# A change to a kernel

A Trainium2 kernel in raw Bass. Each change is traced through the code before it is run; then its result is given, and at the end why.

## The inputs

From the reference program:

~~~python
D_MODEL = 1024
BATCH = 1
SEQ = 256
DEPTH = 2
HEAD_DIM = 64
NSA_HEADS = 8
NSA_KV_GROUPS = 2
NSA_HPG = NSA_HEADS // NSA_KV_GROUPS
CMP_LEN = 32
CMP_STRIDE = 16
CMP_HIDDEN = 256
SEL_BLOCK = 64
SEL_TOPK = 16
WINDOW = 512
NSA_QBLOCK = 64
FORCE_BONUS = 1e4
GLA_HEADS = 4
GLA_DK = 32
GLA_DV = 64
GLA_RANK = 16
GLA_TAU = 16.0
GLA_CHUNK = 64
SG_GROUPS = 4
SG_CH = 64
SG_CHUNK = 128
NSA_W = NSA_HEADS * HEAD_DIM
GLA_W = GLA_HEADS * GLA_DV
SG_W = SG_GROUPS * SG_CH
D_MIX = NSA_W + GLA_W + SG_W
KV_W = NSA_KV_GROUPS * HEAD_DIM
IN_SIZES = (NSA_W, KV_W, KV_W, KV_W, KV_W, KV_W, KV_W, NSA_HEADS * 3,
            GLA_HEADS * GLA_DK, GLA_HEADS * GLA_DK, GLA_W, GLA_RANK, GLA_W, 2 * SG_W)
D_IN = sum(IN_SIZES)
D_FF = -(-8 * D_MODEL // (3 * 256)) * 256
ROPE_THETA = 10000.0
NORM_EPS = 1e-6
DEPTH_2 = 1
BLOCK = 128
DIL_PATTERNS = ((128, 1), (512, 4), (2048, 16))
N_DIL_GROUPS = 3
DIL_HEADS_PER_GROUP = 8
DIL_HEADS = N_DIL_GROUPS * DIL_HEADS_PER_GROUP
TOP_K = 2
def setup_inputs(seed=0):
    out = dict(first_inputs(seed))
    for name, value in second_inputs(seed + 1).items():
        if name != "x":
            out[name + "_2"] = value
    return out
def setup_inputs(seed=0):
    import zlib
    import numpy as np
    out = dict(_drawn_inputs(seed))
    spreads = {}
    factors = {'cmp_pos_k': 4.859,
     'gla_b_up': 2.996,
     'gla_norm': 4.083,
     'sg_ln_g': 3.592,
     'sg_ln_b': 5.397,
     'b_group_2': 4.279,
     'b_router_2': 3.219}
    for name, (base, spread) in spreads.items():
        noise = np.random.default_rng([zlib.crc32(name.encode()), seed]).standard_normal(out[name].shape)
        drawn = base * np.exp(spread * noise) if base else spread * noise
        out[name] = __import__('jax').numpy.asarray(drawn.astype(out[name].dtype))
    for name, factor in factors.items():
        out[name] = (out[name] * factor).astype(out[name].dtype)
    return out
~~~

## The kernel

This version passes the check below. Parts that the changes do not touch are left out, as marked.

~~~python
from contextlib import ExitStack
import numpy as np
import concourse.bass as bass
from concourse import mybir
F32 = mybir.dt.float32
F32R = mybir.dt.float32r
U8 = mybir.dt.uint8
I32 = mybir.dt.int32
ACT = mybir.ActivationFunctionType
ALU = mybir.AluOpType
AX = mybir.AxisListType.X
P = 128
# ... lines 13 to 16 left out
LAYERS = 2
PW = 2048
CW = PW // KC
SLOTS = 3
ARENA = 15960
# ... lines 22 to 35 left out
LEVELS = [64, 32, 16, 8, 4, 2, 1]
# ... lines 37 to 50 left out
BASE2 = LAYERS * PIECES1
MOE0 = BASE2 + P_MOE
# ... lines 53 to 58 left out
PIECES = MOE0 + EP * WORK
SPLIT_AT = 1088
assert WORK % 4 == 3
assert SEQ <= 2 * CAP and UPE == 2 and MOE0 % SLOTS == 2 and EP % SLOTS == 0
# ... lines 63 to 75 left out
CC, CC_W = columns(CC_SIZES)
# ... lines 77 to 119 left out
def build_program(nc, a):
    ctx = ExitStack()
    with ctx:
        def sb(name, shape, dt=F32):
            return ctx.enter_context(nc.sbuf_tensor(name, shape, dt))
        def sem(name):
            return ctx.enter_context(nc.semaphore(name))
# ... lines 127 to 135 left out
        cc = sb("cc", [P, CC_W])
        masks = sb("masks", [P, (len(LEVELS) + 1) * P], U8)
# ... lines 138 to 145 left out
        with nc.sbuf_tensor("arena", [P, ARENA], F32) as arena:
            pass
        with nc.sbuf_tensor("expert_r", [P, EXPERT_R], F32R) as expert_r:
            pass
        bank = [ctx.enter_context(nc.psum_tensor(f"bank{b}", [P, 512], F32)) for b in range(8)]
        def const(name):
            at, n = CC[name]
            return cc[:, at:at + n]
# ... lines 154 to 158 left out
        def place(n, start=None):
# ... lines 160 to 162 left out
            return arena[:, s:s + n]
# ... lines 164 to 179 left out
        route_t = tiny(64)
# ... lines 181 to 191 left out
        AT = arena[:, at_[0] - 1536:at_[0]].rearrange("p (b n) -> p b n", b=3)
        hid = place(2 * CMP_HIDDEN).rearrange("p (k n) -> p k n", k=2)
        gq, gk = arena[:, at_[0] - 512:at_[0] - 256], arena[:, at_[0] - 256:at_[0]]
# ... lines 195 to 222 left out
        sig = arena[:, 0:4096].rearrange("p (t c) -> p t c", t=TT)
        mixed = arena[:, 4096:6144].rearrange("p (t c) -> p t c", t=TT)
        mtmp = arena[:, 6144:6656]
# ... lines 226 to 239 left out
        slot_gate = place(TT * 2 * PAIRS).rearrange("p (t s) -> p t s", t=TT)
        slot_place = place(TT * 2 * PAIRS).rearrange("p (t s) -> p t s", t=TT)
        chosen, placed, mtmp2 = (place(TT * NE).rearrange("p (t e) -> p t e", t=TT) for _ in range(3))
        over, over_rank, over_hot, over_tmp = (place(NE) for _ in range(4))
        counts = place(3 * NE + P)
        from_one = counts[:, 3 * NE:3 * NE + P]
        extra_f = place(EXTRA)
        nat_hi = xT_hi[:, :, :].rearrange("p c t -> p (c t)").rearrange("p (t d) -> p t d", t=TT)
        nat_lo = xT_lo[:, :, :].rearrange("p c t -> p (c t)").rearrange("p (t d) -> p t d", t=TT)
        hid_hi = aux_r[:, 0:512].rearrange("p (c j) -> p c j", c=4)
        hid_lo = aux_r[:, 512:1024].rearrange("p (c j) -> p c j", c=4)
        gate_of = tiny(1)
        landed = [sem(f"raw_landed{s}") for s in range(SLOTS)]
        hi_ready, lo_ready = sem("weight_hi_ready"), sem("weight_lo_ready")
        lo_tail_ready = sem("weight_lo_tail_ready")
        released = sem("weight_slot_released")
        bank_filled = [sem(f"bank_filled{b}") for b in range(8)]
# ... lines 257 to 263 stand in the diff
        silu_ready, act_f_ready, act_hi_ready, act_ready = (
            sem("silu_ready"), sem("act_f32_ready"), sem("act_hi_ready"), sem("act_ready"))
        gate_sum = sem("scores_masked")
        out_done = sem("output_stored")
        pick_ready, xg_f_ready, xg_hi_ready, xg_ready = (
            sem("pick_ready"), sem("tokens_f32_ready"), sem("tokens_hi_ready"), sem("tokens_ready"))
        hid_f_ready, hid_hi_ready, hid_ready = (
            sem("hidden_f32_ready"), sem("hidden_hi_ready"), sem("hidden_split"))
        y_hi_ready = sem("slot_output_hi_ready")
        once_sems = {}
        def once(name):
            if name not in once_sems:
                once_sems[name] = sem(name)
            return once_sems[name]
        def piece(l, i):
            return l * PIECES1 + i
        def use_of(l, name):
            second = isinstance(l, int) and l == LAYERS
# ... lines 282 to 297 left out
        def wait_piece(eng, idx):
            eng.wait_ge(released, idx + SLOTS + 1)
        acts_per_layer = 12
        def moe_piece(s, j):
            return MOE0 + EP * s - 2 + j
        def is_last(s):
            return isinstance(s, int) and s == WORK - 1
        def use_tokens(s, part):
            if isinstance(s, int) and s < 0:
# ... lines 307 to 318 left out
        def moe_empty(eng, use):
            b, n = use
            eng.wait_ge(bank_emptied[b], LAYERS * USED1[b] + USE2[f"moe{b}"][1] + n + 1)
            return bank[b]
        def moe_emptied(eng, use):
            b, n = use
            eng.wait_ge(bank_emptied[b], LAYERS * USED1[b] + USE2[f"moe{b}"][1] + n + 2)
        def moe_filled(eng, b, s, hidden=False):
            if b == 6:
                n = s
            elif isinstance(s, int) and s < 0:
# ... lines 330 to 334 left out
            eng.wait_ge(bank_filled[b], LAYERS * FILLED1[b] + USE2[f"moe{b}"][2] + n + 1)
# ... lines 336 to 356 left out
                for m in range(4):
                    h = swa_head(u, m)
                    par, g = h % 2, h // (SWAH // SWAKV)
                    out.append((slice(64 * par, 64 * par + 64), qTs, h // 2, kTs, 0 if par == g else 1,
                                vs, g * HD, (h % 8) * HD))
            return out
        def sums_at(l, u, k):
            if not (isinstance(l, int) and l == LAYERS):
                return u // 2 * 16 + (k // 4) * 8 + u % 2 + 2 * (k % 4)
            if u < 8:
                return k * 8 + u
            return 16 * (u // 2 - 3) + (k // 4) * 8 + u % 2 + 2 * (k % 4)
        def xs_at(g):
            return 4 + 2 * (g % 2) if g < 2 else 2 * (g - 2)
        block = ctx.enter_context(nc.Block())
        @block.sync
        def _(sp):
# ... lines 374 to 384 stand in the diff
            rounds = MOE0 // SLOTS
            with sp.Fori(1, rounds) as r:
                for s in range(SLOTS):
                    sp.wait_ge(lo_ready, r * SLOTS + s - SLOTS + 1)
                    load(r * SLOTS + s, s)
            for idx in range(rounds * SLOTS, MOE0):
                sp.wait_ge(lo_ready, idx - SLOTS + 1)
                load(idx, idx % SLOTS)
            def load_expert(step, j, e, n, head=False):
                idx = moe_piece(step, j)
                at = sp.snap(MOE0 + EP * e + n)
                sp.wait_ge(lo_ready, idx - SLOTS + 1)
                if not head:
                    sp.wait_ge(lo_tail_ready, idx - SLOTS + 1)
                sp.dma_start(raw[:, j % SLOTS, :], a["stream"][bass.ds(at, 1)]
                             .rearrange("a p n -> (a p) n")).then_inc(landed[j % SLOTS], 16)
# ... lines 401 to 409 left out
            with sp.Fori(1, NE) as e:
                load_step(e, e, e - 1)
            sp.wait_ge(once("extra_ids_ready"), 1)
            before = NE - 1
            for o in range(EXTRA):
                e = sp.value_load(extra_ids[0:1, o:o + 1], min_val=0, max_val=NE - 1)
# ... lines 416 to 419 left out
            sp.wait_ge(once("output_ready"), 2)
            sp.dma_start(a["out"].rearrange("(t p) d -> p t d", p=P), nat[:, :, :]).then_inc(out_done, 16)
            sp.wait_ge(out_done, 16)
        @block.gpsimd
        def _(pool):
            def lower(idx, s, n=PW):
                pool.wait_ge(hi_ready, idx + 1)
                pool.tensor_tensor(w_lo[:, s, 0:n], raw[:, s, 0:n], w_hi[:, s, 0:n].bitcast(F32),
                                   ALU.subtract).then_inc(lo_ready, 1)
            rounds = MOE0 // SLOTS
# ... lines 430 to 432 left out
            for idx in range(rounds * SLOTS, (rounds + 1) * SLOTS):
                lower(idx, idx % SLOTS, PW if idx < MOE0 else SPLIT_AT)
# ... lines 435 to 437 left out
            for idx in range(PIECES // SLOTS * SLOTS, PIECES):
                lower(idx, idx % SLOTS, SPLIT_AT)
        @block.tensor
        def _(pe):
            pe.sem_inc(released, SLOTS)
            for b in range(8):
                pe.sem_inc(bank_emptied[b], 1)
# ... lines 445 to 448 left out
            def weights(idx, s):
                pe.wait_ge(lo_ready, idx + 1)
# ... lines 451 to 464 left out
            def cols_piece(idx, s, out, parts=2, release=True, l=None, after=None):
                w = weights(idx, s)
# ... lines 467 to 524 left out
            def ffn(l, base, nunits):
                def gate_up(u, which, idx, s, after=None):
# ... lines 527 to 529 left out
                    cols_piece(idx, s, bank[b], l=l, after=after)
                def down(u, first, last, idx, s):
# ... lines 532 to 534 left out
                    w = weights(idx, s)
                    pe.wait_ge(act_ready, l * UNITS1 + u + 1)
                    for b in range(4):
                        t, half = b // 2, b % 2
                        for c in range(2):
                            o = c * D + half * 512
                            ins = three(bank[b][:, :],
                                        (a_hi[:, c, t * P:(t + 1) * P], a_lo[:, c, t * P:(t + 1) * P]),
                                        (w[0][:, o:o + 512], w[1][:, o:o + 512]),
                                        first and c == 0, last and c == 1)
                    ins.then_inc(released, 1)
                def unit(u, first=False):
                    i = base + 3 * u
                    s = lambda d: (base + d) % SLOTS
                    gate_up(u, 0, l * PIECES1 + i - 1, s(-1))
                    down(u - 1, first, False, l * PIECES1 + i, s(0))
                    gate_up(u, 1, l * PIECES1 + i + 1, s(1))
                gate_up(0, 0, l * PIECES1 + base, base % SLOTS, after=8)
                gate_up(0, 1, l * PIECES1 + base + 1, (base + 1) % SLOTS)
                unit(1, True)
# ... lines 555 to 561 stand in the diff
                out = wait_empty(pe, l, "small")
                for t in range(TT):
                    for k in range(KC):
                        if t == 0 and k % 2 == 0:
                            acts(l, k // 2 + 1)
                        n = GATES + RANK
                        o = LC["w_small"][0] + k * n
                        ins = pe.matmul(out[:, t * n:(t + 1) * n], xT[:, k, t * P:(t + 1) * P], lc[:, o:o + n],
                                        start=k == 0, stop=k == KC - 1)
                fill(l, "small", ins)
                rows_piece(l, P_GQK, "z0")
                rows_piece(l, P_GV, "z1")
                pe.wait_ge(once("small_ready"), l + 1)
                out = wait_empty(pe, l, "aT")
                for t in range(TT):
                    ins = pe.transpose(out[0:RANK, t * P:(t + 1) * P], zs[:, t, GATES:GATES + RANK], ident)
                fill(l, "aT", ins)
# ... lines 579 to 588 left out
                for n in range(N_CROSS):
# ... lines 590 to 592 left out
                    for j in range(4):
                        lev = 4 * lg + j
                        if lev < len(LEVELS):
# ... lines 596 to 721 left out
            l = LAYERS
            pe.wait_ge(normed, 2 * LAYERS + 1)
# ... lines 724 to 779 left out
            pe.wait_ge(normed, 2 * LAYERS + 2)
# ... lines 781 to 799 left out
            def expert_weights(step, j):
                idx = moe_piece(step, j)
                pe.wait_ge(lo_ready, idx + 1)
                pe.wait_ge(lo_tail_ready, idx + 1)
# ... lines 804 to 850 left out
            def turn(s, par, odd):
# ... lines 852 to 854 left out
                for t in range(TT):
                    g_ = slot_gate[:, t, s:s + 1] if isinstance(s, int) else slot_gate[:, t, bass.ds(s, 1)]
# ... lines 857 to 865 left out
            def step_(s, pair, par, odd, first=False, last=False):
# ... lines 867 to 874 left out
                if not first:
                    put_back(s - 1, first=isinstance(s, int) and s == 1)
# ... lines 877 to 885 left out
                    step_(4 * r + (2 + i), 2 * r + (1 + i // 2), 1 - i // 2, i % 2)
            step_(WORK - 1, PAIRS - 1, (PAIRS - 1) % 2, 0, last=True)
            down_slot(WORK - 1, WORK, 0)
            put_back(WORK - 1, last=True).then_inc(once("experts_done"), 1)
        @block.scalar
        def _(act):
            step = [0]
            def then(ins):
                step[0] += 1
                ins.then_inc(act_step, 1)
                act.wait_ge(act_step, step[0])
            def upper(idx, s, landed_round):
                act.wait_ge(landed[s], 16 * landed_round)
                act.wait_ge(released, idx + 1)
                act.activation(w_hi[:, s, :], raw[:, s, :], ACT.Copy).then_inc(hi_ready, 1)
            def ahead(l, i):
                j = i + SLOTS
                upper(piece(l, j), j % SLOTS, l * (PIECES1 // SLOTS) + j // SLOTS + 1)
            def norm(l, n):
                act.wait_ge(x_ready, (l * 2 if not isinstance(l, int) else 2 * LAYERS) + n + 1)
                for t in range(TT):
                    ins = act.activation(nat[:, t, :], x[:, t, :], ACT.Square, accum_out=sumsq[:, t:t + 1])
                then(ins)
                act.activation(rms[:, 0:TT], sumsq[:, 0:TT], ACT.Sqrt, bias=eps_t[:, 0:1],
                               scale=1.0 / D).then_inc(rms_ready, 1)
            def split_hi(l, names, n0, dst=None):
                for g, name in enumerate(names):
                    wait_emptied(act, l, name)
                    d = xT_hi[:, 2 * g:2 * g + 2, :] if dst is None else dst[:, g * 512:(g + 1) * 512]
                    s_ = xT[:, 2 * g:2 * g + 2, :]
                    if dst is not None:
                        s_ = s_.rearrange("p c t -> p (c t)")
                    act.activation(d, s_, ACT.Copy).then_inc(acts_hi, 1)
                act.wait_ge(acts_hi, l * acts_per_layer + n0 + len(names))
            def soft(l, u, n, S, joint, sink=None, total=4):
                act.wait_ge(negmax_ready, l * 4 + u + 1)
                par = u % 2
                if joint:
                    spans = [(0, n * P, 0, 0), (512, n * SEQ, 4, 1)]
# ... lines 925 to 933 left out
            def pT_evac(l, u, n, dst, waits):
# ... lines 935 to 943 left out
                act.sem_inc(pT_ready, 1)
            def ffn(l, base, nunits):
                def gated(u):
                    if not (isinstance(u, int) and u == 0):
# ... lines 948 to 958 left out
                    gated(u)
                    more(u, -1)
                    more(u, 0)
                    hidden(u)
                    more(u, 1)
                wait_piece(act, l * PIECES1 + base)
                gated(0)
                more(0, 0)
                hidden(0)
                more(0, 1)
                unit(1)
                with act.Fori(2, nunits) as u:
                    unit(u)
                more(nunits, -1)
            def load_layer(l):
                for dst, src in ((lc[:, :], a["lc"]), (w_up[:, :], a["w_up"])):
# ... lines 975 to 987 stand in the diff
                act.wait_ge(once("small_ready"), l + 1)
                act.activation(gates.rearrange("p (t c) -> p t c", t=TT), zs[:, :, 0:GATES],
                               ACT.Sigmoid).then_inc(once("nsa_gates_ready"), 1)
                act.wait_ge(once("nsa_gates_ready"), l + 1)
                act.wait_ge(once("gabs_ready"), l + 1)
                then(act.activation(gabs, gabs, ACT.Exp, scale=-1.0))
                act.activation(gabs, gabs, ACT.Ln, bias=1.0).then_inc(once("gln_ready"), 1)
                act.wait_ge(once("gln_ready"), l + 1)
                ahead(l, 2)
                wait_emptied(act, l, "z2")
                act.activation(z[:, :, Z_GR:Z_GR + 256], z[:, :, Z_GR:Z_GR + 256],
                               ACT.Silu).then_inc(once("silu_r_ready"), 1)
                act.wait_ge(once("silu_r_ready"), l + 1)
                ahead(l, 3)
                act.wait_ge(once("dist_ready"), l + 1)
                act.activation(QE, QE, ACT.Exp, scale=-1.0 / TAU).then_inc(once("decay_ready"), 1)
# ... lines 1004 to 1029 left out
                act.sem_inc(once("qT_ready"), 1)
# ... lines 1031 to 1065 left out
                act.sem_inc(once("hcT_ready"), 1)
                wait_filled(act, l, "o0_1")
                pT_evac(l, 2, 4, pT, None)
                soft(l, 3, 4, Sb, False)
                act.wait_ge(pv_done, l * 2 + 2)
                pT_evac(l, 3, 4, pT, None)
                act.wait_ge(once("cmp_shifted"), l + 1)
                act.activation(cS, cS, ACT.Exp).then_inc(once("cmp_exp_ready"), 1)
                act.wait_ge(once("cmp_exp_ready"), l + 1)
                src = wait_filled(act, l, "cpT")
                act.activation(cpT[:, :, :].rearrange("p c n -> p (c n)"), src[:, :],
                               ACT.Copy).then_inc(bank_emptied[3], 1)
                wait_emptied(act, l, "cpT")
                act.sem_inc(once("cpT_ready"), 1)
                split_hi(l, [f"oT{g}" for g in range(4)], 4)
                for i in range(4):
                    ahead(l, P_OUT + i)
# ... lines 1083 to 1092 stand in the diff
            for i in range(P_GATE):
                ahead(l, i)
            for u in range(12):
                n = 3 if u < 8 else 4
                soft(l, u, n, Sb2, u < 8)
                if u >= 8:
                    q = (u - 8) % 4
                    act.wait_ge(once("sink_diff"), u - 7)
                    act.activation(sink_e[:, q * 8:q * 8 + 8], sink_e[:, q * 8:q * 8 + 8],
                                   ACT.Exp).then_inc(once("sink_exp"), 1)
                    act.wait_ge(once("sink_exp"), u - 7)
                if u > 0:
                    if u - 1 in (7, 9):
                        wait_filled(act, l, {7: "o0_1", 9: "o1_1"}[u - 1])
                    else:
                        act.wait_ge(pv_done, LAYERS * 2 + len([v for v in range(u) if v not in (7, 9, 11)]))
                pT_evac(l, u, n, pT2, None)
# ... lines 1110 to 1128 left out
            norm(l, 2)
            act.wait_ge(normed, 2 * LAYERS + 2)
# ... lines 1131 to 1137 left out
            def upper_next(s, j):
                idx = moe_piece(s, j)
                round_ = (MOE0 - 2 + j + SLOTS) // SLOTS + 1 + EP // SLOTS * s
                act.wait_ge(landed[j % SLOTS], 16 * round_)
                act.wait_ge(released, idx + SLOTS + 1)
# ... lines 1143 to 1190 left out
            turned(WORK - 1)
            hidden_hi(WORK - 1)
            output_hi(WORK - 1, WORK, 1)
            norm(l, 3)
        @block.vector
        def _(dve):
            step = [0]
            def then(ins):
                step[0] += 1
                ins.then_inc(dve_step, 1)
                dve.wait_ge(dve_step, step[0])
            def tt(out, a_, b_, op):
                return dve.tensor_tensor(out, a_, b_, op)
            def bc(ap, axis, n):
                v = ap.unsqueeze(axis)
                shape = list(v.shape)
                shape[axis] = n
                return v.broadcast_to(shape)
            def norm(l, n, src_scaled=None):
                dve.wait_ge(rms_ready, (l * 2 if not isinstance(l, int) else 2 * LAYERS) + n + 1)
                then(dve.reciprocal(rstd, rms))
                for t in range(TT):
                    ins = dve.tensor_scalar(nat[:, t, :], x[:, t, :], rstd[:, t:t + 1], None, ALU.mult)
                    if t == 0:
                        then(ins)
                return ins
            def split(l, names, gain, n0, hi=None, lo=None, at=None):
                total = len(names)
                base = l * acts_per_layer + n0
                def lower(g):
                    dve.wait_ge(acts_hi, base + g + 1)
                    c = 2 * g if at is None else at(g)
                    s_ = xT[:, c:c + 2, :]
                    if hi is None:
                        h_, l_ = xT_hi[:, 2 * g:2 * g + 2, :], xT_lo[:, 2 * g:2 * g + 2, :]
                    else:
                        h_, l_ = hi(g), lo(g)
                        s_ = s_.rearrange("p c t -> p (c t)")
                    tt(l_, s_, h_.bitcast(F32), ALU.subtract).then_inc(acts_ready, 1)
# ... lines 1230 to 1303 left out
            def residual(l, names, i0):
# ... lines 1305 to 1312 left out
                dve.sem_inc(x_ready, 1)
            def ffn(l, base, nunits):
                def unit(u):
                    dve.wait_ge(bank_emptied[4], l * USED1[4] + USE1["gate0"][1] + u + 2)
                    wait_piece(dve, l * PIECES1 + base + 3 * u + 1)
                    if not (isinstance(u, int) and u == 0):
# ... lines 1319 to 1321 left out
                    dve.sem_inc(act_f_ready, 1)
# ... lines 1323 to 1326 left out
                unit(1)
                with dve.Fori(2, nunits) as u:
                    unit(u)
                add_output(l, lambda: wait_piece(dve, l * PIECES1 + base + 3 * nunits - 1))
            def add_output(l, done):
                done()
                for b in range(4):
                    t, half = b // 2, b % 2
                    xs_ = x[:, t, half * 512:(half + 1) * 512]
                    empty(l, f"acc{b}", tt(xs_, bank[b][:, :], xs_, ALU.add))
                    wait_emptied(dve, l, f"acc{b}")
                for b in range(4):
                    wait_emptied(dve, l, f"acc{b}")
                dve.sem_inc(x_ready, 1)
            dve.sem_inc(lo_tail_ready, MOE0)
            then(dve.memset(eps_t, EPS))
            dve.memset(ones, 1.0).then_inc(once("eps_ready"), 1)
# ... lines 1344 to 1352 stand in the diff
                norm(l, 0).then_inc(normed, 1)
                dve.wait_ge(layer_in, l * 48 + 48)
                split(l, [f"hT{g}" for g in range(4)], layer_const("attn_g"), 0)
                then(tt(swm.rearrange("p (g i) -> p g i", g=4),
                        layer_const("sg_w").rearrange("p (g i) -> p g i", g=4), bc(const("tri"), 1, 4), ALU.mult))
                src = wait_filled(dve, l, "small")
                empty(l, "small", dve.tensor_copy(
                    zs[:, :, :], src[:, 0:TT * (GATES + RANK)].rearrange("p (t c) -> p t c", t=TT)))
                wait_emptied(dve, l, "small")
                wait_emptied(dve, l, "small")
                dve.sem_inc(once("small_ready"), 1)
                evac_z(l, 0, "z0")
                evac_z(l, 1, "z1")
                src = wait_filled(dve, l, "aT")
                empty(l, "aT", dve.tensor_copy(aT[0:RANK, :], src[0:RANK, 0:SEQ]))
                wait_emptied(dve, l, "aT")
                wait_emptied(dve, l, "aT")
                dve.sem_inc(once("aT_ready"), 1)
# ... lines 1371 to 1385 left out
                for n, s in enumerate([P] + LEVELS):
# ... lines 1387 to 1401 left out
                for n in range(N_CROSS):
# ... lines 1403 to 1405 left out
                    for j in range(4):
                        lev = 4 * lg + j
                        ins = dve.copy_predicated(AT[:, t, h * P:(h + 1) * P], masks[:, lev * P:(lev + 1) * P],
# ... lines 1409 to 1419 left out
                dve.sem_inc(once("gla_scores_ready"), 1)
# ... lines 1421 to 1494 left out
                dve.sem_inc(once("kT_ready"), 1)
# ... lines 1496 to 1526 left out
                dve.sem_inc(bank_emptied[USE1["cT"][0]], 1)
                block_low(1)
                nsa_mask(l, 1)
                def hidden(w_, name, i):
# ... lines 1531 to 1534 left out
                    dve.sem_inc(once(name + "_sum"), 1)
# ... lines 1536 to 1565 left out
                dve.sem_inc(once("kcT_ready"), 1)
# ... lines 1567 to 1580 left out
                then(tt(S4, S4, c1, ALU.mult))
                then(dve.tensor_reduce(c_sum, S3, AX, ALU.add))
                then(dve.tensor_scalar(c_sum, c_sum, 1e-30, None, ALU.max))
                then(dve.reciprocal(c_sum, c_sum))
                then(tt(c_coef, c_sum, gates.rearrange("p (n c) -> p n c", c=3)[:, :, 0], ALU.mult))
                tt(S3, S3, bc(c_coef, 2, CPAD), ALU.mult).then_inc(once("cmp_probs_ready"), 1)
                dve.wait_ge(once("cmp_probs_ready"), l + 1)
                nsa_out(l, 2)
                wait_emptied(dve, l, "o2_0")
                wait_emptied(dve, l, "o2_1")
                wait_emptied(dve, l, "sgu")
                dve.sem_inc(once("mixers_ready"), 1)
                split(l, [f"oT{g}" for g in range(4)], None, 4)
                residual(l, [f"w{i}" for i in range(4)], P_OUT)
                norm(l, 1).then_inc(normed, 1)
                split(l, [f"fT{g}" for g in range(4)], layer_const("ffn_g"), 8)
                ffn(l, P_FFN, UNITS1)
# ... lines 1598 to 1603 stand in the diff
            dve.sem_inc(x_ready, 1)
            norm(l, 1).then_inc(normed, 1)
            sg_ = lambda name: sc[:, SC[name][0]:SC[name][0] + SC[name][1]]
            split(l, [f"hT{g}" for g in range(4)], sg_("mix_g"), 0)
            for p in range(23):
                wait_piece(dve, piece(l, p))
                src = bank[USE2[f"z{p}"][0]]
                if p < 12 or 18 <= p < 22:
                    dst, c = (qTd, p) if p < 6 else (kTd, p - 6) if p < 12 else (qTs, p - 18)
                    s3 = src[:, :].rearrange("p (c t) -> p c t", c=2)
                    d3 = dst[:, 2 * c:2 * c + 2, :]
                    if 6 <= p < 12:
                        ins = dve.tensor_copy(d3, s3)
                    else:
                        ins = dve.tensor_scalar(d3, s3, HD ** -0.5, None, ALU.mult)
                elif p < 18:
                    ins = dve.tensor_copy(vd[:, :, (p - 12) * CW:(p - 11) * CW],
# ... lines 1621 to 1630 left out
            def mask2(u):
# ... lines 1632 to 1635 left out
                for b in range(3):
# ... lines 1637 to 1639 left out
                    for j, m in enumerate(ms):
                        d0 = CC["dist"][0] + (m if u < 8 else 3) * 3 * P + (0 if b == 0 else P)
                        slope = float(slopes_d[m * DH + u]) if u < 8 else float(slopes_s[swa_head(u, m)])
                        o = m * P if b == 0 else 512 + m * SEQ
                        ins = dve.scalar_tensor_tensor(Sb2[:, par, o:o + w_], cc[:, d0:d0 + w_], slope,
# ... lines 1645 to 1650 left out
                if u < 8:
                    ins.then_inc(negmax_ready, 1)
                    dve.wait_ge(negmax_ready, LAYERS * 4 + u + 1)
# ... lines 1654 to 1658 left out
                ng = route_t[:, 0:4]
                then(dve.tensor_scalar(ng, sk, -1.0, None, ALU.mult))
                tt(nm, nm, bc(ng, 1, TT), ALU.min).then_inc(negmax_ready, 1)
                dve.wait_ge(negmax_ready, LAYERS * 4 + u + 1)
# ... lines 1663 to 1665 left out
            def out2(k):
                u = (7, 9, 11)[k]
                dve.wait_ge(probs_ready, LAYERS * 4 + u + 1)
# ... lines 1669 to 1692 left out
            dve.sem_inc(once("arena_free"), 1)
            dve.sem_inc(once("y_ready"), 1)
# ... lines 1695 to 1714 left out
                wait_emptied(dve, l, f"bs{i}")
                wait_emptied(dve, l, f"bs{i}")
                then(tt(mixed[:, :, cs2], mixed[:, :, cs2], m3, ALU.add))
            dve.sem_inc(once("mixed_ready"), 1)
            split(l, [f"mT{g}" for g in range(4)], None, 10)
            residual(l, [f"w{i}" for i in range(4)], P_OUT2)
            norm(l, 2).then_inc(normed, 1)
            def lower_tail(idx, s):
                dve.wait_ge(hi_ready, idx + 1)
                tt(w_lo[:, s, SPLIT_AT:PW], raw[:, s, SPLIT_AT:PW], w_hi[:, s, SPLIT_AT:PW].bitcast(F32),
                   ALU.subtract).then_inc(lo_tail_ready, 1)
            for g in range(4):
                src = wait_filled(dve, l, f"fT{g}")
                empty(l, f"fT{g}", tt(xT[:, 2 * g:2 * g + 2, :], src[:, :].rearrange("p (c t) -> p c t", c=2),
                                      bc(sg_("ffn_g")[:, 2 * g:2 * g + 2], 2, SEQ), ALU.mult))
                wait_emptied(dve, l, f"fT{g}")
# ... lines 1731 to 1742 stand in the diff
            br = srow[:, S_BR:S_BR + nr]
            empty(l, "route", tt(lg, src[:, 0:TT * nr].rearrange("p (t c) -> p t c", t=TT), bc(br, 1, TT), ALU.add))
            wait_emptied(dve, l, "route")
            wait_emptied(dve, l, "route")
            sl = [80]
            def room(n):
                sl[0] += n
                assert sl[0] <= 512
                return rt[:, sl[0] - n:sl[0]].rearrange("p (t n) -> p t n", t=TT)
            def first_of(vals, top, n, rank):
                eq, best = room(TT * n), room(TT)
                then(tt(eq, vals, top.broadcast_to([P, TT, n]), ALU.is_equal))
                then(tt(eq, eq, bc(rank, 1, TT), ALU.mult))
# ... lines 1756 to 1764 stand in the diff
            el, prod = room(TT * EPG), room(TT * EPG)
            for g in range(NG):
                dst = el if g == 0 else prod
                then(tt(dst, lg[:, :, NG + g * EPG:NG + (g + 1) * EPG],
                        ghot[:, :, g:g + 1].broadcast_to([P, TT, EPG]), ALU.mult))
                if g:
                    then(tt(el, el, prod, ALU.add))
            emax = room(TT)
            then(dve.tensor_reduce(emax[:, :, 0], el, AX, ALU.max))
            sh = rt[:, 0:72].rearrange("p (t c) -> p t c", t=TT)
            then(tt(sh[:, :, 0:NG], lg[:, :, 0:NG], gmax.broadcast_to([P, TT, NG]), ALU.subtract))
# ... lines 1776 to 1781 stand in the diff
            then(dve.tensor_reduce(es_[:, :, 0], sh[:, :, NG:NG + EPG], AX, ALU.add))
            then(dve.reciprocal(gs_[:, :, 0], gs_[:, :, 0]))
            then(dve.reciprocal(es_[:, :, 0], es_[:, :, 0]))
            pe_ = room(TT * EPG)
            then(tt(pe_, sh[:, :, NG:NG + EPG], es_.broadcast_to([P, TT, EPG]), ALU.mult))
            then(dve.tensor_reduce(w1_[:, :, 0], pe_, AX, ALU.max))
            hot1 = first_of(pe_, w1_, EPG, rank)
            rest = room(TT * EPG)
            then(dve.scalar_tensor_tensor(rest, hot1, -2.0, pe_, ALU.mult, ALU.add))
            then(dve.tensor_reduce(w2_[:, :, 0], rest, AX, ALU.max))
            hot2 = first_of(rest, w2_, EPG, rank)
            den = room(TT)
            then(tt(den, w1_, w2_, ALU.add))
            then(dve.reciprocal(den, den))
            then(tt(den, den, gs_, ALU.mult))
            then(tt(w1_, w1_, den, ALU.mult))
            then(tt(w2_, w2_, den, ALU.mult))
            then(tt(hot1, hot1, w1_.broadcast_to([P, TT, EPG]), ALU.mult))
            then(tt(hot2, hot2, w2_.broadcast_to([P, TT, EPG]), ALU.mult))
            then(tt(hot1, hot1, hot2, ALU.add))
            for g in range(NG):
                then(tt(slot_gate[:, :, g * EPG:(g + 1) * EPG], hot1,
# ... lines 1804 to 1809 stand in the diff
            wait_emptied(dve, l, "count")
            then(tt(placed, counts[:, 0:TT * NE].rearrange("p (t e) -> p t e", t=TT), chosen, ALU.mult))
            then(dve.tensor_copy(slot_place[:, :, 0:NE], placed))
            then(dve.tensor_scalar(over, counts[:, 2 * NE:3 * NE], float(CAP), None, ALU.is_gt))
            then(dve.tensor_tensor_scan(over_rank, ones_p[:, 0:NE], over, 0.0, ALU.mult, ALU.add))
            for o in range(EXTRA):
                then(dve.scalar_tensor_tensor(over_hot, over_rank, float(o + 1), over, ALU.is_equal, ALU.mult))
                then(tt(mtmp2, placed, bc(over_hot, 1, TT), ALU.mult))
                then(dve.tensor_reduce(slot_place[:, :, NE + o], mtmp2, AX, ALU.add))
                then(tt(mtmp2, slot_gate[:, :, 0:NE], bc(over_hot, 1, TT), ALU.mult))
                then(dve.tensor_reduce(slot_gate[:, :, NE + o], mtmp2, AX, ALU.add))
                then(tt(over_tmp, over_hot, from_one[:, 0:NE], ALU.mult))
                then(dve.tensor_reduce(extra_f[:, o:o + 1], over_tmp, AX, ALU.add))
            for tab in (slot_gate, slot_place):
                then(dve.memset(tab[:, :, WORK:2 * PAIRS], 0.0))
            v_ = slot_place[:, :, NE:WORK]
            then(dve.tensor_scalar(v_, v_, float(-CAP), None, ALU.add))
# ... lines 1827 to 1829 left out
            def tail_next(s, j):
                lower_tail(moe_piece(s, j) + SLOTS, j % SLOTS)
            def pick_tokens(pair, par):
                at_s = slot_place[:, :, 2 * pair:2 * pair + 2] if isinstance(pair, int) else slot_place[:, :, bass.ds(2 * pair, 2)]
                tt(pick[:, par, :, :].rearrange("p t (b j) -> p t b j", b=2), bc(bc(from_one, 1, 2), 1, TT),
                   bc(at_s, 3, CAP), ALU.is_equal).then_inc(pick_ready, 1)
            def tokens_f32(s, part, f):
# ... lines 1837 to 1841 left out
                dve.sem_inc(xg_f_ready, 1)
# ... lines 1843 to 1854 left out
            def hidden_lo(s):
# ... lines 1856 to 1859 left out
                dve.sem_inc(hid_ready, 1)
            def step_(s, pair, par, odd, first=False, last=False):
# ... lines 1862 to 1871 left out
                    tokens_f32(s, 0, 2 * odd)
                if not first:
                    tail_next(s, 2)
                if not last:
                    tokens_lo(s, 1 - par, 0, 2 * odd)
                if not first:
                    tail_next(s, 3)
                    output_lo(s - 1)
                if not last:
                    tokens_f32(s, 1, 2 * odd + 1)
                    tokens_lo(s, 1 - par, 1, 2 * odd + 1)
                moe_emptied(dve, use_gate(s))
                wait_piece(dve, moe_piece(s, 5))
                tt(hid_f, bank[5][:, :], silu_g, ALU.mult).then_inc(bank_emptied[5], 1)
                moe_emptied(dve, use_up(s))
                dve.sem_inc(hid_f_ready, 1)
                tail_next(s, 4)
# ... lines 1889 to 1894 stand in the diff
            step_(0, 0, 0, 0, first=True)
            step_(1, 0, 0, 1)
            with dve.Fori(0, WORK // 4) as r:
                for i in range(4):
                    step_(4 * r + (2 + i), 2 * r + (1 + i // 2), 1 - i // 2, i % 2)
            step_(WORK - 1, PAIRS - 1, (PAIRS - 1) % 2, 0, last=True)
            hidden_lo(WORK - 1)
            output_lo(WORK - 1)
# ... lines 1903 to 1909 stand in the diff
def rope_table(pos, scale=1.0):
    half = HD // 2
    inv = (1.0 / (np.float32(ROPE_THETA) ** (np.arange(half, dtype=np.float32) / half))).astype(np.float32)
    ang = (pos.astype(np.float32)[:, None] * inv[None, :]).astype(np.float32)
    return (np.cos(ang) * scale).astype(np.float32), (np.sin(ang) * scale).astype(np.float32)
def shape_constants():
    cc = np.zeros((P, CC_W), np.float32)
    def put(name, value):
        at, n = CC[name]
        cc[:value.shape[0], at:at + n] = value.reshape(value.shape[0], n)
    put("ident", np.eye(P, dtype=np.float32))
    tok = np.arange(SEQ)
    by_tile = lambda v: v.reshape(TT, P, -1).transpose(1, 0, 2).reshape(P, -1)
    cq, sq = rope_table(tok, HD ** -0.5)
    ck, sk = rope_table(tok)
    put("cos_q", by_tile(cq))
# ... lines 1926 to 1950 left out
    masks = np.zeros((P, len(LEVELS) + 1, P), np.float32)
    for n, s in enumerate(LEVELS):
        j, q = i[:, None], i[None, :]
        masks[:, n] = (j // (2 * s) == q // (2 * s)) & (j % (2 * s) < s) & (q % (2 * s) >= s)
    masks[:, -1] = np.eye(P, dtype=np.float32)
    return cc, masks.reshape(P, -1)
def kernel(**inputs):
# ... lines 1958 to 1964 left out
    stream = _np.empty((MOE0 + EP * NE, P, PW), _np.float32)
# ... lines 1966 to 1968 left out
    lc = _np.zeros((LAYERS, P, LC_W), _np.float32)
    lrow = _np.empty((LAYERS, R_W), _np.float32)
# ... lines 1971 to 1985 left out
    for l in range(LAYERS):
# ... lines 1987 to 2018 left out
    for e in range(NE):
        at = MOE0 + EP * e
# ... lines 2021 to 2029 left out
    cc, masks = shape_constants()
    arrays = {
        "x": _np.ascontiguousarray(v["x"].reshape(SEQ, D)), "stream": stream, "cc": cc, "masks": masks, "lc": lc,
# ... lines 2033 to 2042 left out
~~~

## The check

Each version is built for the chip and then run in the instruction-level simulator with its race detector on. The run must end, and the outputs must be finite and agree with the reference within bounds. A version can fail by a data race, a semaphore race, a deadlock, NaN or inf, wrong values, a read of memory that it has not written, or a refusal by the build. The simulator fills memory that was never written with NaN and refuses most reads of bytes that still belong to an earlier tile.

## Change 1, to the kernel above

~~~diff
--- before.py
+++ after.py
@@ -257,7 +257,8 @@
         bank_emptied = [sem(f"bank_emptied{b}") for b in range(8)]
         acts_hi, acts_ready = sem("acts_hi_ready"), sem("acts_ready")
         x_ready, rms_ready, normed = sem("x_ready"), sem("rms_ready"), sem("normed_ready")
-        const_in, layer_in = sem("constants_landed"), sem("layer_constants_landed")
+        x_in, tables_in, masks_in = sem("x_landed"), sem("tables_landed"), sem("masks_landed")
+        const_in, layer_in = sem("second_constants_landed"), sem("layer_constants_landed")
         dve_step, act_step = sem("vector_step"), sem("scalar_step")
         negmax_ready, probs_ready = sem("negmax_ready"), sem("probs_ready")
         pT_ready, pv_done = sem("pT_ready"), sem("pv_done")
@@ -374,11 +375,12 @@
             def load(idx, s):
                 sp.dma_start(raw[:, s, :], a["stream"][bass.ds(idx, 1)].rearrange("a p n -> (a p) n")
                              ).then_inc(landed[s], 16)
-            sp.dma_start(x[:, :, :], a["x"].rearrange("(t p) d -> p t d", p=P)).then_inc(const_in, 16)
-            sp.dma_start(cc[:, :], a["cc"]).then_inc(const_in, 16)
-            for s in range(SLOTS):
+            sp.dma_start(x[:, :, :], a["x"].rearrange("(t p) d -> p t d", p=P)).then_inc(x_in, 16)
+            sp.dma_start(cc[:, :], a["cc"]).then_inc(tables_in, 16)
+            load(0, 0)
+            sp.dma_start(arena[:, 0:(len(LEVELS) + 1) * P], a["masks"]).then_inc(masks_in, 16)
+            for s in range(1, SLOTS):
                 load(s, s)
-            sp.dma_start(arena[:, 0:(len(LEVELS) + 1) * P], a["masks"]).then_inc(const_in, 16)
             sp.dma_start(sc[:, :], a["sc"]).then_inc(const_in, 16)
             sp.dma_start(srow, a["srow"].broadcast_to([P, S_W])).then_inc(const_in, 16)
             sp.dma_start(row[:, :], a["rows"][0:1, :].broadcast_to([P, D])).then_inc(const_in, 16)
@@ -555,7 +557,7 @@
                 with pe.Fori(2, nunits) as u:
                     unit(u)
                 down(nunits - 1, False, True, l * PIECES1 + base + 3 * nunits - 1, (base - 1) % SLOTS)
-            pe.wait_ge(const_in, 16 * 6)
+            pe.wait_ge(tables_in, 16)
             with pe.Fori(0, LAYERS) as l:
                 pe.wait_ge(normed, l * 2 + 1)
                 transposes(l, [f"hT{g}" for g in range(4)], nat)
@@ -975,13 +977,13 @@
                     act.dma_start(dst, src[bass.ds(l, 1)].rearrange("a p n -> (a p) n")).then_inc(layer_in, 16)
                 act.dma_start(lrow[:, :], a["lrow"][bass.ds(l, 1)].broadcast_to([P, R_W])).then_inc(layer_in, 16)
             act.wait_ge(once("eps_ready"), 1)
+            load_layer(0)
+            norm(0, 0)
             for s in range(SLOTS):
                 upper(s, s, 1)
             with act.Fori(0, LAYERS) as l:
                 step[0] = 0
                 act.sem_clear(act_step)
-                load_layer(l)
-                norm(l, 0)
                 split_hi(l, [f"hT{g}" for g in range(4)], 0)
                 ahead(l, 0)
                 ahead(l, 1)
@@ -1083,10 +1085,11 @@
                 norm(l, 1)
                 split_hi(l, [f"fT{g}" for g in range(4)], 8)
                 ffn(l, P_FFN, UNITS1)
+                load_layer(1)
+                norm(l + 1, 0)
             l = LAYERS
             step[0] = 0
             act.sem_clear(act_step)
-            norm(l, 0)
             norm(l, 1)
             act.dma_start(row[:, :], a["rows"][1:2, :].broadcast_to([P, D])).then_inc(const_in, 16)
             split_hi(l, [f"hT{g}" for g in range(4)], 0)
@@ -1344,9 +1347,11 @@
             dve.wait_ge(once("eps_ready"), 1)
             dve.memset(vbd[:, :, :], 0.0).then_inc(once("vbd_zero"), 1)
             dve.wait_ge(once("vbd_zero"), 1)
-            dve.wait_ge(const_in, 16 * 6)
+            dve.wait_ge(x_in, 16)
+            dve.sem_inc(x_ready, 1)
+            dve.wait_ge(masks_in, 16)
             then(dve.tensor_copy(masks[:, :], arena[:, 0:(len(LEVELS) + 1) * P]))
-            dve.sem_inc(x_ready, 1)
+            dve.wait_ge(tables_in, 16)
             with dve.Fori(0, LAYERS) as l:
                 step[0] = 0
                 dve.sem_clear(dve_step)
@@ -1598,6 +1603,8 @@
             l = LAYERS
             step[0] = 0
             dve.sem_clear(dve_step)
+            dve.wait_ge(const_in, 16 * 3)
+            dve.wait_ge(layer_in, LAYERS * 48 + 48)
             then(norm(l, 0))
             for t in range(TT):
                 then(tt(x[:, t, :], nat[:, t, :], row[:, :], ALU.mult))
@@ -1731,12 +1738,14 @@
             for g in range(2, 4):
                 wait_emptied(dve, l, f"fT{g}")
             dve.sem_inc(once("router_input_ready"), 1)
-            for idx in range(MOE0, MOE0 + SLOTS):
-                lower_tail(idx, idx % SLOTS)
             dve.wait_ge(once("nat_hi_ready"), 1)
             tt(nat_lo, nat[:, :, :], nat_hi.bitcast(F32), ALU.subtract).then_inc(once("nat_split"), 1)
             dve.wait_ge(once("nat_split"), 1)
             then(dve.memset(ones_p, 1.0))
+            rank = route_t[:, 0:8]
+            for j in range(8):
+                ins = dve.memset(rank[:, j:j + 1], float(8 - j))
+            then(ins)
             nr = NG + NE
             src = wait_filled(dve, l, "route")
             lg = rt[:, 0:TT * nr].rearrange("p (t c) -> p t c", t=TT)
@@ -1756,9 +1765,6 @@
                 then(dve.tensor_reduce(best[:, :, 0], eq, AX, ALU.max))
                 then(tt(eq, bc(rank, 1, TT), best.broadcast_to([P, TT, n]), ALU.is_equal))
                 return eq
-            rank = route_t[:, 0:8]
-            for j in range(8):
-                then(dve.memset(rank[:, j:j + 1], float(8 - j)))
             gmax = room(TT)
             then(dve.tensor_reduce(gmax[:, :, 0], lg[:, :, 0:NG], AX, ALU.max))
             ghot = first_of(lg[:, :, 0:NG], gmax, NG, rank[:, 0:NG])
@@ -1776,6 +1782,7 @@
             tt(sh[:, :, NG:NG + EPG], el, emax.broadcast_to([P, TT, EPG]), ALU.subtract).then_inc(once("route_shifted_a"), 1)
             dve.wait_ge(once("route_shifted_a"), 1)
             dve.memset(sh[:, :, NG + EPG:nr], 0.0).then_inc(once("route_shifted"), 1)
+            lower_tail(MOE0, MOE0 % SLOTS)
             dve.wait_ge(once("route_exp"), 1)
             gs_, es_, w1_, w2_ = room(TT), room(TT), room(TT), room(TT)
             then(dve.tensor_reduce(gs_[:, :, 0], sh[:, :, 0:NG], AX, ALU.add))
@@ -1804,6 +1811,7 @@
                         ghot[:, :, g:g + 1].broadcast_to([P, TT, EPG]), ALU.mult))
             dve.tensor_scalar(chosen, slot_gate[:, :, 0:NE], 0.0, None, ALU.is_gt).then_inc(once("choices_ready"), 1)
             dve.wait_ge(once("choices_ready"), 1)
+            lower_tail(MOE0 + 1, (MOE0 + 1) % SLOTS)
             src = wait_filled(dve, l, "count")
             empty(l, "count", dve.tensor_copy(counts, src[:, 0:3 * NE + P]))
             wait_emptied(dve, l, "count")
@@ -1889,6 +1897,7 @@
                 if not last:
                     tail_next(s, 5)
             pick_tokens(0, 0)
+            lower_tail(MOE0 + 2, (MOE0 + 2) % SLOTS)
             for f in range(4):
                 tokens_f32(f // 2 - 2, f % 2, f)
                 tokens_lo(f // 2 - 2, 0, f % 2, f)
@@ -1903,7 +1912,7 @@
             add_output(l, lambda: dve.wait_ge(once("experts_done"), 1))
             norm(l, 3).then_inc(once("normed_last"), 1)
             dve.wait_ge(once("normed_last"), 1)
-            dve.wait_ge(const_in, 16 * 7)
+            dve.wait_ge(const_in, 16 * 4)
             for t in range(TT):
                 tt(nat[:, t, :], nat[:, t, :], row[:, :], ALU.mult).then_inc(once("output_ready"), 1)
                 dve.wait_ge(once("output_ready"), t + 1)
~~~

### Trace

1. Hunks, in order.
 - Semaphores: `const_in` is split; `x_in`, `tables_in` and `masks_in` are new.
 - SP: x goes to `x_in`, cc to `tables_in`, masks (into arena columns 0..1023) to `masks_in`. Stream piece 0 goes before the masks, pieces 1 and 2 after. sc, srow and row stay on `const_in`.
 - PE: the start wait becomes `tables_in` 16.
 - ACT prologue: `load_layer(0)` and `norm(0, 0)` are put before the `upper` loop and removed from the top of the layer loop.
 - ACT loop end: `load_layer(1)` and `norm(l + 1, 0)` are added; `norm(l, 0)` after the loop is removed.
 - DVE prologue: waits `x_in`, increments `x_ready`, waits `masks_in`, copies the masks, waits `tables_in`.
 - DVE second model: waits `const_in` 48 and `layer_in` 144.
 - DVE routing: three `lower_tail` calls are spread out, and the `rank` memsets move earlier.
 - DVE end: `const_in` 112 becomes 64.

2. Constant counts. Three starts remain on `const_in` (sc, srow, row), so 16*3 = 48 is their full sum. The later ACT load of `rows[1:2]` is the fourth, giving 64. It is issued after `norm(l, 1)` on ACT, which waits for an `x_ready` that DVE gives only after its 48 wait and its multiplies by `row`. So the fourth load cannot help meet the 48. Each of `x_in`, `tables_in` and `masks_in` has one DMA and a wait of 16. The Trainium skill's DMA page says that only the full 16 means that all the data landed; these waits respect that. Closed.

3. Masks in the arena. `(len(LEVELS) + 1) * P` = 8*128 = 1024 columns, written by SP and read by the DVE copy after `dve.wait_ge(masks_in, 16)`. The next DVE instructions follow `then`, which waits for the copy. Later arena use by ACT or PE depends on DVE's `normed`. Closed.

4. `layer_in` counts. Each `load_layer` has three starts, so 48. The prologue gives 48, the end of trip 0 gives 96, the end of trip 1 gives 144 (layer 1 again). DVE waits `l * 48 + 48`: 48, then 96, then 144 after the loop. Trip 0's reload comes on ACT after `ffn`, at the place where the next trip's `load_layer(l)` used to run. No count is ambiguous, since each batch is issued after the previous layer's work. Whether anything in the second model shares space with `lc` is in the omitted allocation lines; the new 144 wait holds DVE in any case.

5. Moved norms. The ACT definition is `def norm(l, n): act.wait_ge(x_ready, (l * 2 if not isinstance(l, int) else 2 * LAYERS) + n + 1)`. It has two branches, one for a loop register and one for a Python integer.
 - Loop end, trip 0: `l + 1` is an expression of the Fori value, so the wait is (0+1)*2 + 0 + 1 = 3.
 - Loop end, trip 1: (1+1)*2 + 0 + 1 = 5, equal to the old post-loop `norm(l, 0)` with l = LAYERS.
 - Prologue: `norm(0, 0)` passes the literal integer 0. `isinstance(0, int)` is true, so the first term is 2 * LAYERS = 4, not 0, and the wait is `x_ready >= 5`.
 The old call in trip 0 passed the Fori value and waited for 0*2 + 1 = 1. Question: can `x_ready` reach 5 at that point?

6. Increments of `x_ready`. The printed ones are all on DVE: the prologue's `dve.sem_inc(x_ready, 1)` (1), one in `residual`, one in `add_output`, and one after the second model's multiply by `row`. Per layer `residual` and `add_output` give 2, so the value is 1 at the start, 3 after layer 0, 5 after layer 1. This agrees with step 5: waits of 1, 3 and 5 for the three norms of index 0. So 5 exists only once both layers have been computed.

7. What DVE does at value 1. After `dve.wait_ge(tables_in, 16)` it enters `dve.Fori(0, LAYERS)`, clears `dve_step`, and its first work is `norm(l, 0).then_inc(normed, 1)`. DVE's own norm opens with `dve.wait_ge(rms_ready, (l * 2 if not isinstance(l, int) else 2 * LAYERS) + n + 1)`; with the Fori value at trip 0 that is 1. `rms_ready` is incremented in the ACT norm, by the `ACT.Sqrt` activation, behind the wait for `x_ready >= 5`. So ACT waits for DVE to finish two layers, and DVE waits for ACT's first Sqrt.

8. Whether another engine breaks the cycle.
 - PE passes `tables_in` and stops at `pe.wait_ge(normed, l * 2 + 1)` = 1, which DVE has not given.
 - Pool stops in `lower` at `hi_ready >= 1`; the ACT `upper` calls now stand after `norm(0, 0)`.
 - SP issues its starting loads, then stops in the first round at `lo_ready >= 3 - 3 + 1 = 1`, which Pool gives.
 None of the three can move, and no printed line of theirs increments `x_ready`. The cycle stands on every schedule.

9. Whether something fails sooner. Up to the block the work is the DMAs into x, cc, raw, arena, sc, srow, row, lc, w_up and lrow, the DVE memsets and the masks copy. ACT waits `eps_ready` before its first DMAs, and its Squares are behind the failed wait. The `step` counters agree: DVE's `then` calls are waited for before `sem_clear(dve_step)`. No new operand form appears: the arena load and the [P,1] memsets existed before. Three more semaphores are added; the skill's overview gives 256 per core, and the full total is not printed, but nothing visible brings it near that. No earlier fault shows.

10. Remaining places. `rank` is now set before `first_of` is called, and one `then(ins)` follows eight memsets to disjoint columns on DVE. The Trainium skill's page on VectorE says that the instruction's drain does not by itself make a same-engine read-after-write safe, so the early columns depend on what comes between. The `then` waits for the last memset's completion on a FIFO engine, and further waits (`route`) come before the read. The `lower_tail` calls keep their order MOE0, MOE0+1, MOE0+2, and come before the first `step_`, so `lo_tail_ready` still counts up in piece order. Whether ACT's uppers of those pieces wait on anything later is in omitted lines. The execution never arrives there.

11. Weighing. The constant split, the reload count and the routing moves close where their lines are printed. The certain fault is the literal 0 passed to `norm`: its integer branch means "second model" and asks for `x_ready >= 5`, while DVE is held at 1 by `rms_ready >= 1`. This is met at the start on every schedule, before any normalised output exists. The forecast is a hang in the first norm.

Verdict before the run: it deadlocks (chance of passing: 2 in 100).

### Result

The version deadlocked.

~~~text
DeadlockException: Deadlock detected!
simulate(): machine quiescent with 15 timeline(s) still parked — deadlock:
  Core 0: ACT waits for DVE, DVE waits for ACT.
  The program has branches, so an instruction said to be still to come may never run.
  Core 0: ACT is stuck at I-6417 (Activation, kernel.py:909): x_ready (Sem125) is 1 and must be >= 5. DVE I-8595 (EventSemaphore, just before kernel.py:1214) would add 1, but comes 421 instructions after I-7750, where DVE is stuck; 4 mo
~~~

## Trying a fix

Step 5 already found this fault. ACT's half of the message, `x_ready` at 1 against `>= 5`, is its 2 * LAYERS + 0 + 1 for the literal in `norm(0, 0)`. DVE's parked wait is step 7's `rms_ready`. The message is cut after "4 mo".

~~~diff
--- before.py
+++ after.py
@@ -905,5 +905,5 @@
                 upper(piece(l, j), j % SLOTS, l * (PIECES1 // SLOTS) + j // SLOTS + 1)
             def norm(l, n):
-                act.wait_ge(x_ready, (l * 2 if not isinstance(l, int) else 2 * LAYERS) + n + 1)
+                act.wait_ge(x_ready, l * 2 + n + 1)
                 for t in range(TT):
                     ins = act.activation(nat[:, t, :], x[:, t, :], ACT.Square, accum_out=sumsq[:, t:t + 1])
~~~

The prologue now waits for 1, which DVE gives after `x_in`. Loop values keep their counts, and l = LAYERS still yields 5 and upward, so no wait is loosened. DVE's norm never receives 0 and stays correct. The remaining risk is what the hang hid: the repeated layer load, a reader of the split constants, and the later `lower_tail` calls beside left-out ACT lines. Their printed counts and order agree, so a pass is likely. Chance of passing: 85 in 100.

The patched version passed the check.

The pass confirms that the first wait is cured and that no second fault was hidden behind it in this check; the patched version was not run on a chip. All the moves are kept and no order is added. "so no wait is loosened" is too wide: the prologue's wait falls from 5 to 1.

## Why change 1 failed

The rule is the code's own semaphore arithmetic: a wait may ask only for a count that is reached without the work behind that wait. Before the change the first layer's norm stood in the layer loop and passed the loop value, so the integer branch was met only with `l = LAYERS`, for which it was written. A chip would hang too: the Trainium skill's page on debugging hangs lists an unsatisfiable set of semaphore waits as a cause. Not run there.

The trace in hindsight. The forecast was right and by the real cause. Step 5 decided it, with the literal 0 taking the integer branch, and steps 6 to 8 closed the cycle. Recounted, these hold: the three index-0 norms at `x_ready` 1, 3, 5; `layer_in` 48, 96, 144; `const_in` 48 and 64. Step 10 left ACT's uppers of the expert pieces open on omitted lines, and steps 4 and 9 left the allocation and the semaphore total open. The failing run stopped before the layers' work; the patched version, with the same moved lines, passed the check, so none of these open points was a fault there.

To carry over. When a call is moved out of a hardware loop, so that a literal replaces the loop value, evaluate every `isinstance(l, int)` branch in the callee for that literal and compare the wait it gives with the semaphore's value there.
